# A change to a kernel

A Trainium2 kernel in Tile. Each change is traced through the code before it is run; then its result is given, and at the end why.

## The inputs

From the reference program:

~~~python
D_MODEL = 2048
BATCH = 1
SEQ = 256
DEPTH = 1
RWKV_WIDTH = D_MODEL // 2
RWKV_HEAD_DIM = 64
RWKV_HEADS = RWKV_WIDTH // RWKV_HEAD_DIM
DECAY_LORA = max(32, int(round(1.8 * RWKV_WIDTH ** 0.5 / 32)) * 32)
AAA_LORA = max(32, int(round(1.8 * RWKV_WIDTH ** 0.5 / 32)) * 32)
GATE_LORA = max(32, int(round(0.6 * RWKV_WIDTH ** 0.8 / 32)) * 32)
RWKV_COLS = 3 * RWKV_WIDTH + DECAY_LORA + AAA_LORA + GATE_LORA
RWKV_SPLITS = (RWKV_WIDTH, 2 * RWKV_WIDTH, 3 * RWKV_WIDTH,
               3 * RWKV_WIDTH + DECAY_LORA, 3 * RWKV_WIDTH + DECAY_LORA + AAA_LORA)
GN_EPS = 64e-5
L2_EPS = 1e-12
POOL_WIDTH = D_MODEL // 2
POOL_WINDOWS = (2, 4, 8, 16)
POOL_GROUPS = len(POOL_WINDOWS)
POOL_GROUP_DIM = POOL_WIDTH // POOL_GROUPS
IN_COLS = RWKV_COLS + POOL_WIDTH + 2 * D_MODEL
IN_SPLITS = (RWKV_COLS, RWKV_COLS + POOL_WIDTH, RWKV_COLS + POOL_WIDTH + D_MODEL)
D_FF = int(math.ceil(8 * D_MODEL / 3 / 256)) * 256
MACARON_WEIGHT = 0.5
NORM_EPS = 1e-6
def setup_inputs(seed: int = 0) -> dict:
    key = jax.random.key(seed)
    ks = iter(jax.random.split(key, 40))
    L, D, W = DEPTH, D_MODEL, RWKV_WIDTH
    def nrm(shape, scale):
        return jax.random.normal(next(ks), shape, jnp.float32) * scale
    def gain(shape):
        return 1.0 + nrm(shape, 0.1)
    return {
        'x': nrm((BATCH, SEQ, D), 1.0),
        'ln_ffn1_pre': gain((L, D)),
        'ln_ffn1_post': gain((L, D)),
        'ffn1_gate': nrm((L, D, D_FF), D ** -0.5),
        'ffn1_up': nrm((L, D, D_FF), D ** -0.5),
        'ffn1_down': nrm((L, D_FF, D), D_FF ** -0.5),
        'ln_mix_pre': gain((L, D)),
        'ln_mix_post': gain((L, D)),
        'w_in': nrm((L, D, IN_COLS), D ** -0.5),
        'rwkv_mu': jax.random.uniform(next(ks), (L, RWKV_COLS), jnp.float32),
        'rwkv_w0': jax.random.uniform(next(ks), (L, W), jnp.float32, -6.0, -0.5),
        'rwkv_w2': nrm((L, DECAY_LORA, W), 0.1),
        'rwkv_a0': nrm((L, W), 0.3),
        'rwkv_a2': nrm((L, AAA_LORA, W), 0.1),
        'rwkv_g2': nrm((L, GATE_LORA, W), GATE_LORA ** -0.5),
        'rwkv_k_k': 0.85 + nrm((L, W), 0.1),
        'rwkv_k_a': gain((L, W)),
        'rwkv_r_k': nrm((L, RWKV_HEADS, RWKV_HEAD_DIM), 0.1),
        'rwkv_gn_w': gain((L, W)),
        'rwkv_gn_b': nrm((L, W), 0.01),
        'w_proj_a': nrm((L, W, D), W ** -0.5),
        'pool_w': nrm((L, POOL_GROUPS, POOL_GROUP_DIM, POOL_GROUP_DIM), POOL_GROUP_DIM ** -0.5),
        'pool_scale': gain((L, POOL_WIDTH)),
        'w_proj_b': nrm((L, POOL_WIDTH, D), POOL_WIDTH ** -0.5),
        'w_out': nrm((L, D, D), D ** -0.5),
        'ln_ffn2_pre': gain((L, D)),
        'ln_ffn2_post': gain((L, D)),
        'ffn2_gate': nrm((L, D, D_FF), D ** -0.5),
        'ffn2_up': nrm((L, D, D_FF), D ** -0.5),
        'ffn2_down': nrm((L, D_FF, D), D_FF ** -0.5),
    }
def setup_inputs(seed=0):
    import zlib
    import numpy as np
    out = dict(_drawn_inputs(seed))
    spreads = {}
    factors = {'rwkv_w2': 3.902, 'rwkv_gn_b': 8.0}
    for name, (base, spread) in spreads.items():
        noise = np.random.default_rng([zlib.crc32(name.encode()), seed]).standard_normal(out[name].shape)
        drawn = base * np.exp(spread * noise) if base else spread * noise
        out[name] = jnp.asarray(drawn.astype(out[name].dtype))
    for name, factor in factors.items():
        out[name] = (out[name] * factor).astype(out[name].dtype)
    return out
~~~

## The kernel

This version passes the check below. Parts that the changes do not touch are left out, as marked.

~~~python
import heapq
import itertools
import math
from collections import deque
from contextlib import ExitStack, contextmanager
import concourse.bacc as bacc
import concourse.bass as bass
import concourse.tile as tile
from concourse import mybir
from concourse.masks import make_identity
F32 = mybir.dt.float32
F32R = mybir.dt.float32r
# ... lines 13 to 16 left out
P = 128
D = 2048
S = 256
DFF = 5632
NKD = D // P
NKF = DFF // P
# ... lines 23 to 25 left out
C = 64
NCH = S // C
RCOLS = 3360
POOL_WINDOWS = (2, 4, 8, 16)
NORM_EPS = 1e-6
GN_EPS = 64e-5
# ... lines 32 to 38 stand in the diff
ENDS = 3, 0, 1, 2
TRAIL = 16
# ... lines 41 to 54 stand in the diff
HOLD = 3e5
MIX_DMA = 2
# ... lines 57 to 65 left out
class Op:
    __slots__ = ("eng", "fn", "a", "k", "pace", "dur", "preds", "succs", "dl", "nom",
# ... lines 68 to 74 stand in the diff
    def __getattr__(s, name):
        fn = getattr(s.real, name)
        return lambda *a, **k: s.plan.add(s.key, name, fn, a, k)
# ... lines 78 to 82 left out
RUN = 16
COLD = 4800.0
# ... lines 85 to 91 stand in the diff
        nc = s.real
# ... lines 93 to 99 stand in the diff
        s.gpsimd = Engine(s, "POOL", nc.gpsimd)
        s.sync = Engine(s, "SP", nc.sync)
    def track(s, ap, tag):
        i = s.tiles[ap.tensor.name] = TileInfo()
        i.tag, i.left, i.slot, i.writes, i.reads = tag, 0, None, [], []
        i.psum, i.lock = tag in ("mm", "pt"), None
        i.seq = s.order[tag] = s.order.get(tag, -1) + 1
        return ap
    def tile(s, shape, dt, tag, name, pool, bufs):
        s.tags[tag] = bufs
# ... lines 110 to 115 stand in the diff
        i = s.tiles.get(t.name)
        if i is None:
# ... lines 118 to 148 left out
        o.i, o.nom, o.stream, o.lag = len(s.ops), s.clk, s.stream, s.lag
        o.preds, o.succs, o.tiles, o.new = set(), [], [], []
# ... lines 151 to 187 left out
        o.psum = [i for i in o.tiles if i.psum]
# ... lines 189 to 193 left out
        psum = any(getattr(s.tiles.get(x.tensor.name), "psum", False) for x in w + r)
# ... lines 195 to 269 left out
    def simulate(s):
# ... lines 271 to 273 left out
        free = dict.fromkeys(engines, 0.0)
        slots = {t: deque(range(n)) for t, n in s.tags.items()}
        turn = dict.fromkeys(s.tags, 0)
# ... lines 277 to 291 left out
        prog, cfg, held, lanes = 0.0, (0, 0), None, []
        def can(o):
# ... lines 294 to 300 stand in the diff
                    few = len(slots["u"]) <= SPARE
                    if q and o.stream != "chain" and few and q[0].nom <= o.nom < q[0].nom + HOLD:
                        return False
                    if q and o.stream == "chain" and len(slots["u"]) <= SPARE2 \
# ... lines 305 to 328 left out
        def go(o):
            nonlocal done, dma, tab, prog, cfg
            e = o.eng
            if o.stream == "main" and e == "PE":
                prog = o.nom
# ... lines 334 to 341 stand in the diff
                    pace, dur = pace + SWITCH, dur + SWITCH
                cfg = o.cfg
# ... lines 344 to 446 left out
    def emit(s):
# ... lines 448 to 464 left out
        with s.tc.manual_schedule():
            for o in order:
                ins = o.fn(*[real(x) for x in o.a], **{n: real(x) for n, x in o.k.items()})
                for i in o.tiles:
# ... lines 469 to 475 left out
                    for b in before:
                        s.tc.add_manual_dep(ins.ins, b.ins.name, info, reason="slot")
                    users[o.eng if not o.nbytes else o.i] = ins
class Block:
    def __init__(s, tc, ctx):
        s.tc = tc
        s.real = real = tc.nc
        E = ctx.enter_context
        s.n = 0
        s.after = []
        s.cp = E(tc.tile_pool(name="cp", bufs=1))
        s.wp = E(tc.tile_pool(name="wp", bufs=1))
        s.up = E(tc.tile_pool(name="up", bufs=1))
        s.tp = E(tc.tile_pool(name="tp", bufs=1))
        s.sp = E(tc.tile_pool(name="sp", bufs=1))
        s.cx = itertools.count()
        s.dp = E(tc.tile_pool(name="dp", bufs=1, space=bass.MemoryType.DRAM))
# ... lines 493 to 498 stand in the diff
        real.gpsimd.memset(s.mhalf, -0.5)
    def nm(s, p):
        s.n += 1
        return f"{p}_{s.n}"
    def tile(s, pool, shape, dt, tag, p, bufs):
        return s.plan.tile(shape, dt, tag, s.nm(p), pool, bufs)
    def const(s, shape, name, dt=F32):
        return s.plan.track(s.cp.tile(list(shape), dt, tag=name, name=name), "c_" + name)
    def unit(s, shape=(P, 1024), dt=F32, p="u"):
        return s.tile(s.up, shape, dt, "u", p, NUNITS)
    def tmp(s, p="t"):
        return s.tile(s.tp, [P, 512], F32, "t", p, TB)
# ... lines 511 to 514 left out
    def psum(s, p="pt"):
# ... lines 516 to 519 left out
        return s.plan.track(s.dp.tile(list(shape), F32, tag=name, name=name), "dram")
    @contextmanager
    def set(s, **k):
        old = {n: getattr(s.plan, n) for n in k}
        for n, v in k.items():
            setattr(s.plan, n, v)
        yield
        for n, v in old.items():
            setattr(s.plan, n, v)
    def raw(s, own=False):
        if own:
            return s.unit(p="w32")
        return s.tile(s.wp, [P, 1024], F32, "w32", "w32", W32_BUFS)
    def pair_HL(s, hold=False):
        if hold:
            return s.unit(dt=F32R, p="kH"), s.unit(dt=F32R, p="kL")
        return (s.tile(s.wp, [P, 1024], F32R, "wH", "wH", WS_BUFS),
                s.tile(s.wp, [P, 1024], F32R, "wL", "wL", WS_BUFS))
    def get_w(s, w, j, n, c0, cw, own=False):
        w32 = s.raw(own)
# ... lines 540 to 543 left out
    def two(s, w32, j, n, cw, hold=False):
        wH, wL = s.pair_HL(hold)
# ... lines 546 to 549 left out
    def split(s, v, H, L):
        s.nc.scalar.copy(H, v)
        s.nc.vector.tensor_tensor(out=L, in0=v, in1=H.bitcast(F32), op=ALU.subtract)
    def load_w(s, w, k0, nk, c0, cw, hold=False):
# ... lines 554 to 560 left out
        w32 = s.raw(True)
        wH, wL = s.pair_HL(True)
# ... lines 563 to 567 left out
        nc.tensor.matmul(ps, aH, bH, start=start, stop=False, **k)
        nc.tensor.matmul(ps, aH, bL, start=False, stop=False, **k)
        return nc.tensor.matmul(ps, aL, bH, start=False, stop=stop, **k)
    def gemm_tok(s, w, c0, at, KT, evac, lead=False, trail=False, xs=None, cw=512):
        pss = [s.bank() for _ in range(2)]
# ... lines 573 to 600 left out
    def by_half(s, w, c0, k0, k1, do, keep, done=None, between=None):
# ... lines 602 to 609 left out
                done(h)
    def sums(s, x, out):
# ... lines 612 to 638 stand in the diff
        def get(k, n):
            w32[k] = (n, s.get_w(w, k, n, c0, 512, own=True))
        def split(k):
            n, t = w32[k]
            keep(s.two(t, k, n, 512))
        ps = s.bank("warm")
        for _ in range(WARM):
            s.nc.tensor.transpose(ps[:, :P], s.ident, s.ident)
        seq = itertools.count()
# ... lines 648 to 684 left out
    def T_at(T):
        return lambda k: (T[k // 4][0][:, k % 4], T[k // 4][1][:, k % 4])
    def transpose_split(s, src, T, j, h, gT=None, stream="side"):
        nc = s.nc
# ... lines 689 to 695 stand in the diff
            gs = [gT[:, j * 4 + i:j * 4 + i + 1] for i in range(4)]
            for i, g in enumerate(gs):
                nc.scalar.activation(out=dH[:, i], in_=ps[:, i], func=AF.Copy, scale=g)
            for i, g in enumerate(gs):
                nc.vector.scalar_tensor_tensor(out=dL[:, i], in0=ps[:, i], scalar=g,
                                               in1=dH[:, i].bitcast(F32), op0=ALU.mult,
# ... lines 702 to 736 stand in the diff
    def raw4(s, k, wf, cf, wl, cl):
        va, vb = [s.raw().rearrange("p (a c) -> p a c", a=2) for _ in range(2)]
        for dst, kk, w, c0 in ((va[:, 0], k, wl, cl), (vb[:, 0], k, wf, cf),
# ... lines 740 to 751 stand in the diff
class Columns:
    def __init__(s, blk, wf, cf, wl, cl, at, KT, sm, quads, bank, apart=None):
        s.b, s.wf, s.cf, s.wl, s.cl, s.at, s.KT, s.sm = blk, wf, cf, wl, cl, at, KT, sm
        s.quads, s.new, s.apart = quads, bank, apart
# ... lines 756 to 758 left out
        s.left = dict(f0=std + n, f1=std, l0=std + n, l1=std + n)
# ... lines 760 to 763 left out
        s.banks, s.t4 = {}, {}
    def mul(s, b, x, wt, stop=False):
        s.left[b] -= 1
        new = b not in s.banks
        if new:
            s.banks[b] = (s.apart if b[0] == "p" else s.new)(b)
        s.b.mm3(s.banks[b], *x, *wt, new, stop or s.left[b] == 0,
                skip_group_check=True)
    def rows(s, k, h):
        xH, xL = s.at(k)
        return xH[:, h * P:h * P + P], xL[:, h * P:h * P + P]
    def pair(s, k, b):
        w, c0 = (s.wf, s.cf) if b == "f" else (s.wl, s.cl)
        for i, wH, wL in s.b.load_w(w, k, 2, c0, 512):
            for h in range(2):
                s.mul(f"{b}{h}", s.rows(i, h), (wH, wL))
    def early(s, k):
        q = s.b
        V = q.nc.vector
        va, vb = q.raw4(k, s.wf, s.cf, s.wl, s.cl)
        t13 = q.unit((P, 2, 512), F32, "t13")
# ... lines 785 to 792 stand in the diff
        end = k == s.quads[-1]
        s.mul("l0", s.rows(k, 0), b11, end)
        s.mul("f1", S_[1], t2, end)
        s.mul("f0", S_[0], t1, end)
        s.mul("l1", S_[2], t3, end)
    def late(s, k):
        q = s.b
        vc = q.raw().rearrange("p (a c) -> p a c", a=2)
# ... lines 801 to 810 stand in the diff
        u0, s2, p5 = [q.tmp(n) for n in ("u0", "s2", "p5")]
        A.copy(u0, b["l0"])
        A.copy(p5, b["f0"])
        V.tensor_tensor(out=b["f1"], in0=b["f1"], in1=u0, op=ALU.add)
        A.copy(s2, b["f1"])
        V.tensor_tensor(out=b["f0"], in0=b["f0"], in1=s2, op=ALU.add)
        V.tensor_tensor(out=b["l1"], in0=b["l1"], in1=s2, op=ALU.add)
        V.tensor_tensor(out=b["f1"], in0=b["l1"], in1=p5, op=ALU.add)
    def quad(s, k):
        q = s.b
        V = q.nc.vector
        va, vb = q.raw4(k, s.wf, s.cf, s.wl, s.cl)
        t13 = q.unit((P, 2, 512), F32, "t13")
        V.tensor_tensor(out=t13, in0=va, in1=vb[:, :1].to_broadcast([P, 2, 512]),
                        op=ALU.subtract)
        b11, b22 = q.halves(va)
        V.tensor_tensor(out=vb[:, 0], in0=va[:, 0], in1=t13[:, 1], op=ALU.add)
        t4 = q.tmp("t4")
# ... lines 829 to 835 stand in the diff
        s.mul("p5", S_[0], t1)
        s.mul("p7", S_[2], t3)
        s.mul("p6", S_[1], t2)
        end = k == s.quads[-1]
        s.mul("l0", s.rows(k + 1, 0), b21, end)
        s.mul("l1", s.rows(k + 1, 1), t4, end)
    def merge(s):
        q, b = s.b, s.banks
        A, V = q.nc.scalar, q.nc.vector
        add = lambda o, x, y: V.tensor_tensor(out=o, in0=x, in1=y, op=ALU.add)
# ... lines 846 to 857 left out
class Kernel(Block):
    def block_seq(s, J, N, ev):
        own = []
        nf = len(J.rest)
        lates = list(J.quads)
        for i, k in enumerate(J.rest):
            own.append(lambda k=k: J.pair(k, "f"))
            while lates and (i >= 1 or i == nf - 2):
                k2 = lates.pop(0)
                own.append(lambda k=k2: J.late(k))
                if i < nf - 2:
                    break
        own.append(lambda: ev("f"))
        for k in J.rest:
            own.append(lambda k=k: J.pair(k, "l"))
        if N and N.quads:
            n, m = len(N.quads), len(own)
            a = FIRST if J.quads == [] else 0.0
            pos = [round((a + (1 - a) * (i + 0.5) / n) * (m - 3)) for i in range(n)]
            for i in reversed(range(n)):
                items = [lambda k=N.quads[i]: N.early(k)]
                if i == n - 1:
                    items.append(N.join)
                own[pos[i]:pos[i]] = items
        for fn in own:
            fn()
# ... lines 884 to 914 stand in the diff
        s.gemm_tok(wg, 0, at, NKD, hold(0), lead=True, xs=xs)
        if xs:
            xs[3]()
        ev("f", pss[0])
        s.gemm_tok(wu, 0, at, NKD, hold(1))
        ev("l", pss[1])
# ... lines 921 to 927 stand in the diff
                              su, [2 * i for i in range(quads[b])],
                              s.psum if b % 2 else s.bank)
        for b in range(1, nb):
# ... lines 931 to 938 stand in the diff
            t = s.tmp("rb")
            s.nc.vector.tensor_copy(t[:, :P], rs[h].to_broadcast([P, P]))
            with s.set(stream="side"):
# ... lines 942 to 965 stand in the diff
            quads = list(J.quads)
            def col(b):
                for h in range(2):
                    ev(c + (b == "l"), h, J.banks[f"{b}{h}"])
# ... lines 970 to 973 left out
            stop = KT - (min(TRAIL, KT - 2 * nq) if c else 0)
            seq = [(k, "f") for k in J.rest] + [(k, "l") for k in J.rest if k < stop]
            for i, (k, b) in enumerate(seq):
                J.pair(k, b)
# ... lines 978 to 984 stand in the diff
                        if i + 1 < len(J.rest) and c:
                            J.plus("l")
                            done["q"] = True
                        if i + 1 > len(J.rest):
# ... lines 989 to 1011 left out
    def post(s, gpost, fac, resid, emit, reload, last=False):
# ... lines 1013 to 1068 left out
    def next_pre(s, gT):
        nc, n = s.nc, {}
        uT = s.new_T(4)
        ss = [s.small(4, "ss2") for _ in range(2)]
        rs = [s.small(1, "rs", bufs=8) for _ in range(2)]
        def square(h, c, ap):
            with s.set(lag=8000.0):
                s.sumsq(ap, ss[h][:, c:c + 1])
                if c == ENDS[-1]:
                    s.rstd(ss[h], D, rs[h])
# ... lines 1079 to 1085 stand in the diff
                    n[h] = 0
                s.nc.vector.transpose(
                    out=T1[h].rearrange("p (q c k t) -> p c k q t", q=4, k=4,
                                           t=32)[:, c - EDGE],
# ... lines 1090 to 1096 stand in the diff
                                for t in s.T_at(uT)(j)]
                        g, o = gT()[:, j:j + 1], v[:, j // 4 - EDGE, j % 4]
                        nc.scalar.activation(out=H, in_=o, func=AF.Copy, scale=g)
                        nc.vector.scalar_tensor_tensor(out=L, in0=o, scalar=g,
# ... lines 1101 to 1104 left out
    def tok(s, w, c0, at, KT, evac):
        pss = [s.bank() for _ in range(2)]
        for k0 in range(0, KT, 4):
            for k, wH, wL in s.load_w(w, k0, min(4, KT - k0), c0, 512):
                xH, xL = at(k)
                for h in range(2):
                    s.mm3(pss[h], xH[:, h * P:h * P + P], xL[:, h * P:h * P + P], wH, wL,
                          k == 0, k == KT - 1)
        for h in range(2):
            evac(h, pss[h])
    def pairs(s, w, cols, at, KT, kh, evacs):
        pss = [[s.bank() for _ in range(2)] for _ in cols]
# ... lines 1117 to 1128 left out
        banks = [s.bank("mc") for _ in range(0, len(blocks), 2)]
# ... lines 1130 to 1176 left out
    def shift(s, src, m, mc, outs):
        nc = s.nc
        for i, (z, out) in enumerate(zip(src, outs)):
# ... lines 1180 to 1184 left out
            nc.scalar.activation(out=one[0], in_=z, func=AF.Copy,
                                 scale=s.col["mu"][:m, mc + i:mc + i + 1])
# ... lines 1187 to 1189 left out
    def tokens(s, w, c0, cw, at, rs, ev, dma):
        nc = s.nc
        sg, T1 = [], []
        def evac(h, ps):
            sg.append(s.tmp("zt"))
            nc.scalar.activation(out=sg[h][:, :cw], in_=ps[:, :cw], func=AF.Copy, scale=rs[h])
            if dma:
                if not h:
# ... lines 1198 to 1204 stand in the diff
            v = s.carry_raw(T1[0], True)
            for j in range(0, nk, 2):
                ev(j, [v[:, i] for i in range(j, min(j + 2, nk))])
# ... lines 1208 to 1218 left out
    def mixer(s, prm, uT, rs, resid, emit, gpost, reload):
        nc = s.nc
        w_in = prm["w_in"]
        at = s.T_at(uT)
        s.setup_late()
# ... lines 1224 to 1230 stand in the diff
        lq = s.unit((P, 4, S), F32R, "lq")
        lz = [lq[:, i] for i in range(4)] + [s.const([P, S], "lgs", F32R)]
        def halves(dst, r, lows):
            nc.scalar.copy(dst, r)
            for R in lows:
                nc.vector.tensor_tensor(out=dst[R], in0=r[R], in1=dst[R].bitcast(F32),
                                        op=ALU.subtract)
# ... lines 1238 to 1277 left out
        def gb_g(c):
            sg = sgb[c] = [s.tmp("sgb"), s.tmp("sgb")]
            s.tok(w_in, GB + c * 512, at, NKD, ev_sig(lambda h: sg[h]))
        def pb_g(c):
            sg = sgb[c]
# ... lines 1283 to 1287 left out
        def pool_g(b):
            def ev_b(j, zs):
                g = len(mixes)
                mixes.append(s.unit((P, 2, 2, S), F32R, "mxT"))
                s.pool_window(POOL_WINDOWS[g], zs, mixes[g])
# ... lines 1293 to 1322 stand in the diff
            if x[0] == "l":
                s.tokens(w_in, 3 * W, 288, at, rs, ev_l, "l0" in Z_DMA)
            elif x[0] in "rkv":
# ... lines 1326 to 1330 left out
            elif x[0] == "c":
                with s.set(stream="chain", lag=0.0):
                    chain(n)
            else:
# ... lines 1335 to 1342 stand in the diff
            zp = next(s.zb)
            o = zp[:, 16:]
            if len(z.shape) > 2:
# ... lines 1346 to 1349 left out
            while st < win:
                nx = s.tmp("pl")[:, :S + 16]
# ... lines 1352 to 1384 left out
    def rwkv(s, hf, z, lz, prm, yH, yL):
        nc = s.nc
        V, A, G, T = nc.vector, nc.scalar, nc.gpsimd, nc.tensor
# ... lines 1388 to 1391 left out
        def reg(p, *shape):
            return s.unit((P, *shape), F32, p)
        ch = lambda t: t.rearrange("p i (c t) -> p i c t", c=NCH)
        fl = lambda t: t.rearrange("p i t -> p (i t)")
# ... lines 1396 to 1408 left out
        sq = reg("sq", 4, S)
# ... lines 1410 to 1412 left out
        sw = reg("sw", 4, S)
# ... lines 1414 to 1419 left out
        a = reg("aa", 4, S)
        for q in range(2):
            ps = s.psum("pa").rearrange("p (i t) -> p i t", i=2)
            lora(ps, 1, q)
# ... lines 1424 to 1437 stand in the diff
        t5 = (2, NCH, 2, C)
        BK = [reg("BK", *t5), reg("BK", *t5)]
        AR = [[reg("AR", *t5) for _ in range(2)] for _ in range(2)]
        EVp, ODp = reg("ev", 2, 4, NCH, 32), reg("od", 2, 4, NCH, 32)
        EVs, ODs = [t.rearrange("p b i c t -> p i c b t") for t in (EVp, ODp)]
        two = lambda t: t.rearrange("p i (b t) -> p i b t", b=2)
# ... lines 1444 to 1447 left out
        BKt = [reg("Bt", *t5), reg("Bt", *t5)]
        ps = s.psum("pn")
# ... lines 1450 to 1454 left out
        V.tensor_scalar(out=n1, in0=ps[:, :16], scalar1=1e-24, scalar2=None, op0=ALU.max)
# ... lines 1456 to 1461 left out
        V.transpose(out=vt.rearrange("p u g t -> p g u t"),
                    in_=v.rearrange("p i (g u t) -> p (i g) u t", u=2, t=32))
        for b in range(4):
            for u in range(2):
                o = (64 if b < 2 else 0) + u * 32
                dst = (EVp if b < 2 else ODp)[o:o + 32, b % 2]
                G.dma_start(out=dst.rearrange("p i c t -> p (i c t)"),
                            in_=vt[b * 32:b * 32 + 32, u].rearrange("p g t -> p (g t)"))
        for q in range(2):
            ps = s.psum("pk").rearrange("p (i t) -> p i t", i=2)
            for i in range(2):
                for h in range(2):
                    o = h * 512 + (2 * q + i) * P
# ... lines 1475 to 1481 stand in the diff
        V.tensor_tensor(out=fl(k2), in0=fl(k2), in1=fl(k), op=ALU.mult)
        r = z["r"]
        qb = reg("qb", 4, S)
# ... lines 1485 to 1490 left out
        V.tensor_tensor(out=fl(a), in0=fl(kk), in1=fl(a), op=ALU.mult)
# ... lines 1492 to 1554 left out
        V.transpose(out=wt, in_=Xd.unsqueeze(2).to_broadcast([P, 32, 2, 16]))
# ... lines 1556 to 1558 left out
        for kq in range(31):
            n, m = kq // 2 + 1, 31 - kq
            pr = s.rtmp("pr")[:, :n * m].rearrange("p (a b) -> p a b", a=n)
            V.tensor_tensor(out=pr, in0=wt[:, kq + 1:, kq].unsqueeze(1).to_broadcast([P, n, m]),
# ... lines 1563 to 1569 stand in the diff
        for o in (32, 0):
            V.transpose(out=tt[:, :, o:o + 32], in_=t11.rearrange("p s g -> p g s"))
        for h in range(2):
            G.memset(tt[h * 64 + 32:h * 64 + 64, :, :32], 0.0)
        ps = s.psum("pM").rearrange("p (g t) -> p g t", g=16)
# ... lines 1575 to 1581 left out
        ps = s.psum("pX").rearrange("p (g t) -> p g t", g=16)
# ... lines 1583 to 1589 left out
        def fill_g(t):
            G.dma_start(out=t[:, 0], in_=prm["g2"][:P, hs])
            for b in range(4):
# ... lines 1593 to 1599 stand in the diff
            for i in range(4):
                for R, h, ev in ((E, 0, EVs), (O, 1, ODs)):
                    T.matmul(pu[R, i].rearrange("p (b t) -> p b t", b=2),
# ... lines 1603 to 1650 left out
                            op0=ALU.mult, op1=ALU.add)
            s3 = s.small(4, "g3", bufs=2)
# ... lines 1653 to 1659 stand in the diff
                  for t in (yt, yx)]
            for t in ts:
                V.transpose(out=t, in_=src)
# ... lines 1663 to 1685 left out
def kernel_body(tc, x, ln_ffn1_pre, ln_ffn1_post, ffn1_gate, ffn1_up, ffn1_down,
# ... lines 1687 to 1691 left out
    prm = dict(w_in=w_in[0], mu=rwkv_mu[0], w0=rwkv_w0[0], w2=rwkv_w2[0], a0=rwkv_a0[0],
               a2=rwkv_a2[0], g2=rwkv_g2[0], k_k=rwkv_k_k[0], k_a=rwkv_k_a[0],
               r_k=rwkv_r_k[0].rearrange("h d -> (h d)"), gn_w=rwkv_gn_w[0],
               gn_b=rwkv_gn_b[0], pool_w=pool_w[0], pool_scale=pool_scale[0],
               w_proj_a=w_proj_a[0], w_proj_b=w_proj_b[0], w_out=w_out[0],
               ln_mix_pre=ln_mix_pre[0], ln_ffn2_pre=ln_ffn2_pre[0])
    with ExitStack() as ctx:
# ... lines 1699 to 1705 left out
        g1 = s.col["ln_ffn1_pre"]
        xT = [s.unit((P, 4, S), F32, "xT") for _ in range(4)]
        def at_tok(u):
            return lambda h, c: u[h][c // 2][:, (c % 2) * 512:(c % 2) * 512 + 512]
        uT, rs, _, square = s.next_pre(lambda: g1)
        def load(k, n):
# ... lines 1712 to 1721 left out
        def turn(k):
            H, L = s.T_at(uT)(k)
            v, g = xT[k // 4][:, k % 4], g1[:, k:k + 1]
# ... lines 1725 to 1730 stand in the diff
            for i in range(4):
                q.append(s.unit((P, 4 * S), F32, "xq"))
                nc.scalar.activation(out=q[i], in_=xT[i].rearrange("p k t -> p (k t)"),
# ... lines 1734 to 1741 left out
        def finish():
# ... lines 1743 to 1753 left out
        uT2, rs2, pre2, _ = s.next_pre(lambda: s.col["ln_mix_pre"])
# ... lines 1755 to 1763 left out
        def emit1(h, c, ap):
            pre2(h, c, ap)
# ... lines 1766 to 1772 stand in the diff
        def emit2(h, c, ap):
            pre3(h, c, ap)
# ... lines 1775 to 1777 left out
        def emit(h, c, ap, queue=nc.sync):
# ... lines 1779 to 1798 left out
def kernel(**inputs):
# ... lines 1800 to 1807 left out
    for name in _INS:
        a = _np.ascontiguousarray(inputs[name])
        arrays[f"in_{name}_dram"] = a
        args.append(nc.dram_tensor(f"in_{name}_dram", a.shape, _mybir.dt.from_np(a.dtype),
                                   kind="ExternalInput").ap())
    for name, a in laid_out(inputs):
        arrays[f"in_{name}_dram"] = a
        args.append(nc.dram_tensor(f"in_{name}_dram", a.shape, _mybir.dt.from_np(a.dtype),
                                   kind="ExternalInput").ap())
    for i, (shape, dtype) in enumerate(_OUTS):
        dt = _mybir.dt.from_np(_np.dtype(dtype))
        args.append(nc.dram_tensor(f"out_{i}_dram", shape, dt, kind="ExternalOutput").ap())
# ... lines 1820 to 1824 left out
~~~

## The check

Each version is built for the chip and then run in the instruction-level simulator with its race detector on. The run must end, and the outputs must be finite and agree with the reference within bounds. A version can fail by a data race, a semaphore race, a deadlock, NaN or inf, wrong values, a read of memory that it has not written, or a refusal by the build. The simulator fills memory that was never written with NaN and refuses most reads of bytes that still belong to an earlier tile. Tile gives a tile its slot at its first write; tiles of one tag take their slots in the order in which the code first writes them, while other ready work may be reordered; a deadlock over slots is found when the kernel is built.

## Change 1, to the kernel above

~~~diff
--- before.py
+++ after.py
@@ -32,7 +32,7 @@
 DECAY_C = math.exp(-0.5)
 W32_BUFS = 5
 WS_BUFS = 5
-NUNITS = 34
+NUNITS = 36
 STAG = 6
 LEAD = 16
 EDGE = 3
@@ -41,14 +41,13 @@
 WARM = 16
 WARM2 = 8
 TB = 6
-HB = 2
 AHEAD = 40000.0
 EASE = 2.0
-GATE1 = [0, 0, 2, 4, 3, 4, 3, 4, 3, 4, 3]
-GATE2 = [0, 0, 3, 4, 3, 4, 3, 4, 3, 4, 3]
+GATE1 = [0, 0, 3, 4, 4, 4, 4, 3, 4, 3, 4]
+GATE2 = [0, 0, 3, 4, 4, 4, 4, 3, 4, 3, 4]
 OUT_QUADS = ((2, 3, 1.0), (2, 1, 1.0))
-DOWN1 = ((8, 1, 2.4), (10, 1, 1.3))
-DOWN2 = ((8, 1, 2.4), (10, 1, 1.3))
+DOWN1 = ((9, 1, 2.2), (11, 1, 1.2))
+DOWN2 = ((9, 1, 2.2), (11, 1, 1.2))
 SCRATCH = 1024
 SPARE = 1
 SPARE2 = 4
@@ -68,7 +67,7 @@
                  "stream", "tiles", "new", "left", "ready", "start", "end", "i", "tab",
                  "nbytes", "lag", "cfg", "psum", "run")
 class TileInfo:
-    __slots__ = ("tag", "left", "slot", "seq", "writes", "reads", "psum", "dl", "home", "lock", "kind")
+    __slots__ = ("tag", "left", "slot", "seq", "writes", "reads", "psum", "dl", "home", "lock", "kind", "lent")
 class Engine:
     def __init__(s, plan, key, real):
         s.plan, s.key, s.real = plan, key, real
@@ -85,7 +84,10 @@
 SQ = 11
 STAY = 400.0
 TABLES = {AF.Exp: (0,), AF.Sigmoid: (2,), AF.Tanh: (0, 2, 18), AF.Silu: (18,)}
-IN_ORDER = ("w32", "wH", "wL", "hH", "hL")
+LENT = ("w32", "wH", "wL")
+KEEP = 6
+LEND = 9
+IN_ORDER = ("w32", "wH", "wL")
 class Plan:
     def __init__(s, tc):
         s.tc, s.real = tc, tc.nc
@@ -93,7 +95,7 @@
         s.ops, s.tiles, s.tags, s.masks = [], {}, {}, {}
         s.order = {}
         s.shadow = bacc.Bacc("TRN2", target_bir_lowering=False, num_devices=1)
-        s.clk, s.stream, s.lag, s.behind = 0.0, "main", 12000.0, None
+        s.clk, s.stream, s.lag, s.behind, s.lend = 0.0, "main", 12000.0, None, False
         s.vector = Engine(s, "DVE", nc.vector)
         s.scalar = Engine(s, "ACT", nc.scalar)
         s.tensor = Engine(s, "PE", nc.tensor)
@@ -110,6 +112,7 @@
         t = s.track(s.shadow.dram_tensor(name, tuple(shape), dt).ap(), tag)
         s.tiles[name].home = pool, list(shape), dt
         s.tiles[name].kind = name.rsplit("_", 1)[0]
+        s.tiles[name].lent = s.lend and tag in LENT
         return t
     def region(s, ap):
         t = ap.tensor
@@ -294,7 +297,11 @@
             for i in o.new:
                 if i.slot is not None:
                     continue
-                if not slots[i.tag] or (i.tag in IN_ORDER and turn[i.tag] != i.seq):
+                if i.tag in IN_ORDER and turn[i.tag] != i.seq:
+                    return False
+                if not slots[i.tag]:
+                    if i.lent and len(slots["u"]) > KEEP:
+                        continue
                     return False
                 if i.tag == "u" and len(slots["u"]) <= max(SPARE, SPARE2):
                     q = streams.get("chain")
@@ -334,8 +341,10 @@
             o.start = now
             for i in o.new:
                 if i.slot is None:
+                    turn[i.tag] += 1
+                    if not slots[i.tag]:
+                        i.tag, i.home = "u", (s.units, *i.home[1:])
                     i.slot = slots[i.tag].popleft()
-                    turn[i.tag] += 1
             pace, dur = o.pace, o.dur
             if e == "PE":
                 if o.cfg != cfg:
@@ -493,6 +502,7 @@
         s.pm = E(tc.tile_pool(name="pm", bufs=1, space=PSUM))
         s.pt = E(tc.tile_pool(name="pt", bufs=1, space=PSUM))
         s.nc = s.plan = Plan(tc)
+        s.plan.units = s.up
         s.ident = s.const([P, P], "ident")
         make_identity(real, s.ident)
         s.mhalf = s.const([P, 16], "mhalf")
@@ -612,27 +622,19 @@
         nc = s.nc
         V = nc.vector
         fl = lambda t: t.rearrange("p a b t -> p (a b t)")
-        a11, a21 = x[:, :, 0, :P], x[:, :, 0, P:]
-        a12, a22 = x[:, :, 1, :P], x[:, :, 1, P:]
+        (a11, a21), (a12, a22) = [[x[:, :, b, h] for h in range(2)] for b in range(2)]
         f = s.unit((P, 4, 2, P), F32, "sf")
-        V.scalar_tensor_tensor(out=f[:, 0], in0=a21, scalar=-1.0, in1=a22, op0=ALU.mult,
+        g = f if len(x.shape) < 6 else f.rearrange("p m a (i t) -> p m a i t", i=4)
+        V.scalar_tensor_tensor(out=g[:, 0], in0=a21, scalar=-1.0, in1=a22, op0=ALU.mult,
                                op1=ALU.subtract)
-        V.scalar_tensor_tensor(out=f[:, 1], in0=f[:, 0], scalar=-1.0, in1=a11,
+        V.scalar_tensor_tensor(out=g[:, 1], in0=g[:, 0], scalar=-1.0, in1=a11,
                                op0=ALU.mult, op1=ALU.subtract)
-        V.tensor_tensor(out=f[:, 2], in0=a11, in1=a21, op=ALU.subtract)
-        V.tensor_tensor(out=f[:, 3], in0=a12, in1=f[:, 1], op=ALU.subtract)
+        V.tensor_tensor(out=g[:, 2], in0=a11, in1=a21, op=ALU.subtract)
+        V.tensor_tensor(out=g[:, 3], in0=a12, in1=g[:, 1], op=ALU.subtract)
         fH, fL = [s.unit((P, 4, 2, P), F32R, n_) for n_ in ("sH", "sL")]
         s.split(fl(f), fl(fH), fl(fL))
         for i in range(2):
             out.append([(fH[:, m, i], fL[:, m, i]) for m in range(4)])
-    def sums_of(s, T, out):
-        xH, xL = T
-        x = s.unit((P, 2, 2, S), F32, "sx")
-        s.nc.vector.tensor_tensor(out=x.rearrange("p a b t -> p (a b t)"),
-                                  in0=xH.bitcast(F32).rearrange("p k t -> p (k t)"),
-                                  in1=xL.bitcast(F32).rearrange("p k t -> p (k t)"),
-                                  op=ALU.add)
-        s.sums(x, out)
     def head(s, w, c0, KT, do, keep, xs):
         load, turn, square = xs[:3]
         w32 = {}
@@ -689,7 +691,7 @@
         with s.set(stream=stream):
             ps = s.psum("tr").rearrange("p (k t) -> p k t", k=4)
             for i in range(4):
-                last = nc.tensor.transpose(ps[:, i], src[:, i * P:(i + 1) * P], s.ident)
+                last = nc.tensor.transpose(ps[:, i], src[:, i], s.ident)
         dH = T[j][0][:, :, h * P:h * P + P]
         dL = T[j][1][:, :, h * P:h * P + P]
         if gT is not None:
@@ -702,35 +704,46 @@
                                                op1=ALU.subtract)
             return last
         s.split(ps, dH, dL)
-    def turn(s, T1, h, src, flat=False):
-        to = "p (h q k t) -> p h k q t" if flat else "p (q h k t) -> p h k q t"
-        s.nc.vector.transpose(out=T1.rearrange(to, q=4, h=2, t=32)[:, h],
+    def turn(s, T1, h, src):
+        s.nc.vector.transpose(out=T1.rearrange("p (h q k t) -> p h k q t", q=4, h=2,
+                                               t=32)[:, h],
                               in_=src.rearrange("p (k q t) -> p k q t", q=4, t=32))
+    def turned(s, src):
+        T1 = s.unit(p="T1")
+        s.nc.vector.transpose(
+            out=T1.rearrange("p (q m t) -> p m q t", q=4, t=32),
+            in_=src.rearrange("p k h (q t) -> p (k h) q t", q=4))
+        return T1
+    @staticmethod
+    def by4(ps):
+        return ps.rearrange("p (k c) -> p k c", k=4)
     def carry_raw(s, T1, flat=False):
         nc = s.nc
         m = T1.shape[1]
-        x = s.unit((P, 1024), F32, "x32")[:, :m]
         n = 2 if flat else 1
         d = s.dram((n * P, m // n), f"cx{next(s.cx)}")
         nc.sync.dma_start(out=d.rearrange("(h p) c -> p h c", h=n) if flat else d,
                           in_=T1.rearrange("p (h c) -> p h c", h=n) if flat else T1)
+        if flat:
+            return s.fetch(d, m, 8).rearrange("p (b k t) -> p k b t", b=8, t=32)
+        return s.fetch(d, m, 4), d
+    def fetch(s, d, m, n):
+        x = s.unit((P, 1024), F32, "x32")[:, :m]
         for q in range(4):
-            nc.sync.dma_start(
-                out=x[q * 32:q * 32 + 32].rearrange("s (i c) -> s i c", i=4 * n),
+            s.nc.sync.dma_start(
+                out=x[q * 32:q * 32 + 32].rearrange("s (i c) -> s i c", i=n),
                 in_=d.rearrange("(i s) (q c) -> q s i c", s=32, q=4)[q])
-        if flat is None:
-            return x
-        if flat:
-            return x.rearrange("p (b k t) -> p k b t", b=8, t=32)
-        return x.rearrange("p (i h k t) -> p k h i t", i=4, h=2, k=4)
-    def carry(s, T1, T, j=None):
-        v = s.carry_raw(T1)
+        return x
+    def carry(s, T1, T, raws, j=None):
+        x, d = s.carry_raw(T1)
         if j is None:
             T.extend(s.new_T(1))
             j = -1
-        for h in range(2):
-            H, L = [t.rearrange("p k (h i t) -> p k h i t", h=2, i=4)[:, :, h] for t in T[j]]
-            s.split(v[:, :, h], H, L)
+        raws.append(lambda: s.fetch(d, 1024, 4).rearrange("p (i a b h t) -> p a b h i t",
+                                                          i=4, a=2, b=2, h=2))
+        H, L = [t.rearrange("p k (h c) -> p (k h) c", h=2)
+                .rearrange("p m (i t) -> p i m t", i=4) for t in T[j]]
+        s.split(x.rearrange("p (i m t) -> p i m t", i=4, t=32), H, L)
     def sumsq(s, src, acc):
         s.nc.scalar.activation(out=s.rtmp("junk").bitcast(mybir.dt.bfloat16), in_=src,
                                func=AF.Square, accum_out=acc)
@@ -740,12 +753,9 @@
                                (va[:, 1], k + 1, wf, cf), (vb[:, 1], k + 1, wl, cl)):
             s.nc.sync.dma_start(out=dst, in_=w[kk * P:kk * P + P, c0:c0 + 512])
         return va, vb
-    def halves(s, v, tag=None):
+    def halves(s, v):
         m = v.shape[1]
-        if tag:
-            wH, wL = [s.tile(s.wp, [P, 512], F32R, tag + n, tag + n, HB) for n in "HL"]
-        else:
-            wH, wL = s.pair_HL()
+        wH, wL = s.pair_HL()
         H, L = [t[:, :m * 512].rearrange("p (a c) -> p a c", a=m) for t in (wH, wL)]
         s.split(v, H, L)
         return [(H[:, i], L[:, i]) for i in range(m)]
@@ -785,8 +795,11 @@
         V.tensor_tensor(out=t13, in0=va, in1=vb[:, :1].to_broadcast([P, 2, 512]),
                         op=ALU.subtract)
         V.tensor_tensor(out=va[:, 1], in0=va[:, 0], in1=t13[:, 1], op=ALU.add)
-        t4 = s.t4[k] = q.tmp("t4")
-        V.tensor_tensor(out=t4, in0=vb[:, 1], in1=va[:, 1], op=ALU.subtract)
+        i = s.quads.index(k)
+        if i % 2 == 0:
+            s.t4[i] = q.unit((P, 2, 512), F32, "t4")
+        V.tensor_tensor(out=s.t4[i - i % 2][:, i % 2], in0=vb[:, 1], in1=va[:, 1],
+                        op=ALU.subtract)
         b11, t2 = q.halves(va)
         t1, t3 = q.halves(t13)
         S_ = s.sm[k // 2]
@@ -801,10 +814,12 @@
         for i, (w, c0) in enumerate(((s.wf, s.cf), (s.wl, s.cl))):
             q.nc.sync.dma_start(out=vc[:, i], in_=w[k * P + P:k * P + 2 * P, c0:c0 + 512])
         b22, b21 = q.halves(vc)
-        t4, = q.halves(s.t4[k].unsqueeze(1), "h")
+        i = s.quads.index(k)
+        if i % 2 == 0:
+            s.h4 = q.halves(s.t4[i][:, :min(2, len(s.quads) - i)])
         s.mul("f0", s.sm[k // 2][3], b22)
         s.mul("l0", s.rows(k + 1, 0), b21)
-        s.mul("l1", s.rows(k + 1, 1), t4)
+        s.mul("l1", s.rows(k + 1, 1), s.h4[i % 2])
     def join(s):
         q, b = s.b, s.banks
         A, V = q.nc.scalar, q.nc.vector
@@ -829,7 +844,9 @@
         V.tensor_tensor(out=t4, in0=vb[:, 1], in1=vb[:, 0], op=ALU.subtract)
         t1, t3 = q.halves(t13)
         t2, b21 = q.halves(vb)
-        t4, = q.halves(t4.unsqueeze(1), "h")
+        h4 = q.unit((P, 2, 512), F32R, "h4")
+        q.split(t4, h4[:, 0], h4[:, 1])
+        t4 = h4[:, 0], h4[:, 1]
         S_ = s.sm[k // 2]
         s.mul("p1", s.rows(k, 0), b11)
         s.mul("f0", S_[3], b22)
@@ -884,31 +901,27 @@
         ev("l")
     def ffn(s, wg, wu, wd, uT, rs, gpost, resid, emit, reload, quads, downs, xs=None):
         nc = s.nc
-        hT, sm = [], []
+        hT, raws = [], []
         at = s.T_at(uT)
         nb = NKF // 4
-        def evac(r, T1, banks):
-            sig = [None, None]
+        def evac(r, banks):
+            sig = []
             def ev(c, pss=None):
+                if c == "f":
+                    sig.append(s.unit((P, 4, 2, P), F32, "sg"))
                 for h in range(2):
-                    ps = pss[h] if pss else banks[f"{c}{h}"]
+                    ps, sg = s.by4(pss[h] if pss else banks[f"{c}{h}"]), sig[0][:, :, h]
                     if c == "f":
-                        sig[h] = s.tmp("sg")
-                        nc.scalar.activation(out=sig[h], in_=ps, func=AF.Silu, scale=r[h])
-                        continue
-                    if isinstance(r[h], float):
-                        nc.vector.tensor_tensor(out=sig[h], in0=ps, in1=sig[h], op=ALU.mult)
+                        nc.scalar.activation(out=sg, in_=ps, func=AF.Silu, scale=r[h])
+                    elif isinstance(r[h], float):
+                        nc.vector.tensor_tensor(out=sg, in0=ps, in1=sg, op=ALU.mult)
                     else:
-                        nc.vector.scalar_tensor_tensor(out=sig[h], in0=ps, scalar=r[h],
-                                                       in1=sig[h], op0=ALU.mult,
-                                                       op1=ALU.mult)
-                    if not T1:
-                        T1.append(s.unit(p="T1"))
-                    s.turn(T1[0], h, sig[h])
+                        nc.vector.scalar_tensor_tensor(out=sg, in0=ps, scalar=r[h], in1=sg,
+                                                       op0=ALU.mult, op1=ALU.mult)
                 if c == "l":
-                    s.carry(T1[0], hT)
+                    s.carry(s.turned(sig[0]), hT, raws)
             return ev
-        ev = evac(rs, [], None)
+        ev = evac(rs, None)
         pss = [], []
         def hold(i):
             return lambda h, ps: pss[i].append(ps)
@@ -921,7 +934,7 @@
         rb = s.rtmp("rsb")
         s.spread(rs, rb)
         su = []
-        nT = s.normed(uT, rb, su, max(quads))
+        nT = s.normed(uT, rb, su, max(quads), xs and xs[4])
         jobs = {}
         for b in range(1, nb):
             jobs[b] = Columns(s, wg, b * 512, wu, b * 512, s.T_at(nT) if b > 1 else at, NKD,
@@ -931,8 +944,10 @@
             J = jobs[b]
             while s.after and b == 3:
                 s.after.pop(0)()
-            s.block_seq(J, jobs.get(b + 1), evac([1.0, 1.0] if b > 1 else rs, [], J.banks))
-        s.down(wd, s.T_at(hT), NKF, s.post(gpost, 0.5, resid, emit, reload, xs is None), hT, sm,
+            with s.set(lend=b < LEND):
+                s.block_seq(J, jobs.get(b + 1),
+                            evac([1.0, 1.0] if b > 1 else rs, J.banks))
+        s.down(wd, s.T_at(hT), NKF, s.post(gpost, 0.5, resid, emit, reload, xs is None), raws,
                downs)
     def spread(s, rs, out):
         for h in range(2):
@@ -942,24 +957,28 @@
                 ps = s.psum("rb")
                 s.nc.tensor.transpose(ps[:, :P], t[:, :P], s.ident)
             s.nc.scalar.copy(out[:, h * P:h * P + P], ps[:, :P])
-    def normed(s, uT, rb, su, most):
+    def normed(s, uT, rb, su, most, raw=None):
         nc = s.nc
         V = nc.vector
         nT = s.new_T(len(uT))
         fl = lambda t: t.rearrange("p k t -> p (k t)")
         for i in range(len(uT)):
             (uH, uL), (nH, nL) = uT[i], nT[i]
-            x = s.unit((P, 4, S), F32, "nx")
-            with s.set(behind=s.late):
-                V.tensor_tensor(out=fl(x), in0=fl(uH).bitcast(F32), in1=fl(uL).bitcast(F32),
-                                op=ALU.add)
+            if raw:
+                x = raw(i)
+            else:
+                x = s.unit((P, 4, S), F32, "nx")
+                with s.set(behind=s.late):
+                    V.tensor_tensor(out=fl(x), in0=fl(uH).bitcast(F32),
+                                    in1=fl(uL).bitcast(F32), op=ALU.add)
             V.tensor_tensor(out=x, in0=x, in1=rb.unsqueeze(1).to_broadcast([P, 4, S]),
                             op=ALU.mult)
             s.split(fl(x), fl(nH), fl(nL))
             if i < (most + 1) // 2:
-                s.sums(x.rearrange("p (a b) t -> p a b t", a=2), su)
+                s.sums(x.rearrange("p (a b) (h t) -> p a b h t", a=2, h=2), su)
         return nT
-    def down(s, wd, at, KT, ev, hT, sm, plan):
+    def down(s, wd, at, KT, ev, raws, plan):
+        sm = []
         for c, (nq, first, step) in ((0, plan[0]), (2, plan[1])):
             J = Columns(s, wd, c * 512, wd, c * 512 + 512, at, KT, sm,
                         [2 * i for i in range(nq)], s.bank, s.psum)
@@ -978,7 +997,7 @@
                 if quads and i + 1 >= first + step * (nq - len(quads)):
                     k = quads.pop(0)
                     if 2 * len(sm) <= k:
-                        s.sums_of(hT[len(sm) // 2], sm)
+                        s.sums(raws[len(sm) // 2](), sm)
                     J.quad(k)
                     if not quads:
                         J.merge()
@@ -1079,7 +1098,7 @@
         T1 = {}
         def emit(h, c, ap):
             if c < EDGE:
-                s.transpose_split(ap, uT, c, h, gT())
+                s.transpose_split(s.by4(ap), uT, c, h, gT())
             else:
                 if h not in T1:
                     T1[h] = s.unit(p="T1")[:, :(4 - EDGE) * 512]
@@ -1090,7 +1109,7 @@
                     in_=ap.rearrange("p (k q t) -> p k q t", q=4, t=32))
                 n[h] += 1
                 if n[h] == 4 - EDGE:
-                    x = s.carry_raw(T1[h], None)
+                    x, _ = s.carry_raw(T1[h])
                     v = x.rearrange("p (i c k t) -> p c k i t", i=4, k=4, t=32)
                     for j in range(4 * EDGE, 16):
                         H, L = [t[:, h * P:h * P + P].rearrange("p (i t) -> p i t", i=4)
@@ -1198,7 +1217,7 @@
                     T1.append(s.unit(p="T1")[:, :nk * S])
                 if cw < nk * P:
                     nc.gpsimd.memset(sg[h][:, cw:nk * P], 0.0)
-                s.turn(T1[0], h, sg[h][:, :nk * P], True)
+                s.turn(T1[0], h, sg[h][:, :nk * P])
         nk = -(-cw // P)
         s.gemm_tok(w, c0, at, NKD, evac, cw=cw)
         if dma:
@@ -1224,7 +1243,9 @@
         sgb0 = s.unit((P, 2, 512), F32, "sgb0")
         def ev_sig(dst):
             def ev(h, ps):
-                nc.scalar.activation(out=dst(h), in_=ps, func=AF.Sigmoid, scale=rs[h])
+                o = dst(h)
+                nc.scalar.activation(out=o, in_=ps if len(o.shape) < 3 else s.by4(ps),
+                                     func=AF.Sigmoid, scale=rs[h])
             return ev
         GA, GB = RCOLS + W, RCOLS + W + D
         s.gemm_tok(w_in, GB, at, NKD, ev_sig(lambda h: sgb0[:, h]), lead=True)
@@ -1293,30 +1314,26 @@
             s.tokens(w_in, RCOLS + b * 512, 512, at, rs, ev_b, POOL_DMA[b])
         sga = []
         def ga_g(c):
-            sg = s.unit((P, 2, 512), F32, "sga")
+            sg = s.unit((P, 4, 2, P), F32, "sga")
             sga.append(sg)
-            s.tok(w_in, GA + c * 512, at, NKD, ev_sig(lambda h: sg[:, h]))
+            s.tok(w_in, GA + c * 512, at, NKD, ev_sig(lambda h: sg[:, :, h]))
         def at_a(k):
             return yT[k // 4][0][:, k % 4], yT[k // 4][1][:, k % 4]
         mT = s.new_T(4)
         mbs = {}
+        raws = []
         def ev_pa(c):
-            T1 = []
             def ev(h, ps):
                 if h == 0:
                     mbs[c] = s.unit((P, 2, 512), F32, "mb")
                     nc.sync.dma_start(out=mbs[c], in_=msp[c])
-                sg = sga[c][:, h]
-                nc.vector.tensor_tensor(out=sg, in0=ps, in1=sg, op=ALU.mult)
-                nc.vector.tensor_tensor(out=sg, in0=sg, in1=mbs[c][:, h], op=ALU.add)
+                sg = sga[c][:, :, h]
+                nc.vector.tensor_tensor(out=sg, in0=s.by4(ps), in1=sg, op=ALU.mult)
+                nc.vector.tensor_tensor(out=sg, in0=sg, in1=s.by4(mbs[c][:, h]), op=ALU.add)
                 if c >= MIX_DMA:
                     s.transpose_split(sg, mT, c, h)
-                    return
-                if not h:
-                    T1.append(s.unit(p="T1"))
-                s.turn(T1[0], h, sg)
-                if h:
-                    s.carry(T1[0], mT, c)
+                elif h:
+                    s.carry(s.turned(sga[c]), mT, raws, c)
             return ev
         for x in MIX_ORDER.split():
             n = int(x[1])
@@ -1335,8 +1352,8 @@
                 {"B": gb_g, "b": pb_g, "A": ga_g}[x[0]](n)
         for c in range(4):
             s.gemm_tok(prm["w_proj_a"], c * 512, at_a, NKW, ev_pa(c))
-        s.down(prm["w_out"], s.T_at(mT), NKD, s.post(gpost, 1.0, resid, emit, reload), mT,
-               [], OUT_QUADS)
+        s.down(prm["w_out"], s.T_at(mT), NKD, s.post(gpost, 1.0, resid, emit, reload), raws,
+               OUT_QUADS)
     def pool_window(s, win, zs, mxT):
         nc = s.nc
         for i, z in enumerate(zs):
@@ -1424,14 +1441,14 @@
             for i in range(2):
                 A.activation(out=a[:, 2 * q + i], in_=ps[:, i], func=AF.Sigmoid,
                              bias=col("a0", 2 * q + i))
-        pc = reg("pc", 4, S)
+        pc = sw
         one = s.mask[:, 1, C - 1:].to_broadcast([P, C])
         for i in range(4):
             for c in range(0, S, C):
                 V.tensor_tensor_scan(out=pc[:, i, c:c + C], data0=one, data1=sw[:, i, c:c + C],
                                      initial=0.0, op0=ALU.mult, op1=ALU.add)
         lam = reg("lm", 4, S)
-        ilam = reg("il", 4, S)
+        ilam = pc
         A.activation(out=fl(lam), in_=fl(pc), func=AF.Exp, scale=-DECAY_C)
         A.activation(out=fl(ilam), in_=fl(pc), func=AF.Exp, scale=DECAY_C)
         E, O = slice(0, 64), slice(64, 128)
@@ -1475,7 +1492,7 @@
                     T.transpose(ps[:, i, h * P:h * P + P], nbf[:, o:o + P], s.ident)
             V.tensor_tensor(out=kk[:, 2 * q:2 * q + 2], in0=kk[:, 2 * q:2 * q + 2], in1=ps,
                             op=ALU.mult)
-        k2 = reg("k2", 4, S)
+        k2 = sq
         for i in range(4):
             A.activation(out=k2[:, i], in_=a[:, i], func=AF.Identity, scale=col("k_a", i),
                          bias=col("oka", i))
@@ -1563,7 +1580,7 @@
                             in1=tw[:, :n, kq:kq + 1].to_broadcast([P, n, m]), op=ALU.mult)
             V.tensor_tensor(out=tw[:, :n, kq + 1:], in0=tw[:, :n, kq + 1:], in1=pr,
                             op=ALU.add)
-        tt = reg("tt", 16, C)
+        tt = BK[1].rearrange("p i c j t -> p (i c j) t")
         t11 = T3[:, :512].rearrange("p (s g) -> p s g", g=16)
         m1 = Z[:, 512:].rearrange("p (g t) -> p g t", g=16)
         V.transpose(out=t11, in_=tw)
@@ -1593,7 +1610,8 @@
                 G.dma_start(out=t[b * 32:b * 32 + 32, 1], in_=prm["g2"][P:, hs])
         gH, gL = s.split_w(fill_g)
         A.copy(gH[64:, 1], gL[64:, 1].bitcast(F32))
-        yn = reg("yn", 4, NCH, C)
+        yn = BK[0].rearrange("p i c j t -> p (i c j t)").rearrange("p (i c t) -> p i c t", i=4,
+                                                                   c=NCH)
         v4 = lambda ps: ps[:, :256].rearrange("p (i t) -> p i t", i=4)
         for c in range(NCH):
             pu = v4(s.psum("pU"))
@@ -1653,7 +1671,8 @@
             G.tensor_tensor(out=s3, in0=s2, in1=s.mhalf[:, :4], op=ALU.pow)
             V.tensor_tensor(out=yc, in0=yc, in1=s3.unsqueeze(2).to_broadcast([P, 4, C]),
                             op=ALU.mult)
-        yt, yx = reg("yt", 4, S), reg("yx", 4, S)
+        yt, yx = [t.rearrange("p i c j t -> p (i c j t)").rearrange("p (i t) -> p i t", i=4)
+                  for t in BKt]
         for q in range(2):
             src = yn[:, 2 * q:2 * q + 2].rearrange("p i c (b t) -> p (i c b) t", t=32)
             ts = [t[:, 2 * q:2 * q + 2].rearrange("p i (g t) -> p (i g) t", t=32)
@@ -1725,6 +1744,12 @@
             nc.scalar.activation(out=H, in_=v, func=AF.Copy, scale=g)
             nc.vector.scalar_tensor_tensor(out=L, in0=v, scalar=g, in1=H.bitcast(F32),
                                            op0=ALU.mult, op1=ALU.subtract)
+        def scaled(i):
+            with s.set(behind=s.late):
+                for k in range(4):
+                    nc.scalar.activation(out=xT[i][:, k], in_=xT[i][:, k], func=AF.Copy,
+                                         scale=g1[:, 4 * i + k:4 * i + k + 1])
+            return xT[i]
         sq = []
         def squares():
             q = []
@@ -1766,7 +1791,7 @@
             nc.gpsimd.dma_start(out=hsp[0, h, :, c * 512:c * 512 + 512], in_=ap)
         s.ffn(ffn1_gate[0], ffn1_up[0], ffn1_down[0], uT, rs, ln_ffn1_post[0],
               at_tok(xr), emit1, load_to(xr, lambda h: x[0, h * P:h * P + P]),
-              GATE1, DOWN1, (load, turn, squares, finish))
+              GATE1, DOWN1, (load, turn, squares, finish, scaled))
         uT3, rs3, pre3, _ = s.next_pre(lambda: s.col["ln_ffn2_pre"])
         h1 = [[s.unit(p="h1") for _ in range(2)] for _ in range(2)]
         h2 = [[s.unit(p="h2") for _ in range(2)] for _ in range(2)]
~~~

### Trace

1. The hunks in order.
 - Constants: `NUNITS` 34 to 36; `HB` removed; GATE and DOWN counts change.
 - `TileInfo.lent`, `LENT`, `KEEP`, `LEND`: a `w32`/`wH`/`wL` tile may take a `u` slot.
 - `sums`: accepts 5-D or 6-D `x`; `sums_of` goes.
 - `transpose_split`: indexes `src[:, i]`. `turn`, `turned`, `carry_raw`, `fetch`, `carry`: new layouts, and `raws` closures.
 - `halves`: loses `hH`/`hL`. `early`/`late` pair `t4` in units; `quad` uses an `h4` unit.
 - `evac`: one `sg` unit of (P,4,2,P).
 - `normed`: may take `scaled(i)`.
 - `down`: takes `raws`.
 - Mixer: `sga` becomes (P,4,2,P).
 - `rwkv`: aliases `pc`, `ilam`, `k2`, `tt`, `yn`, `yt`, `yx` onto older units.

2. Space. A unit is 1024 fp32, 4 KiB per partition, so two more cost 8 KiB. The removed `[P, 512]` F32R tiles were 2 KiB each, two tags by `HB = 2`, which is 8 KiB. The sum does not move, so this closes.

3. Does the new transpose put elements in the right place? `turned` reads `src` as (m=(k h), q, t) and writes `T1` as (q, m, t). Because VectorE transposes 32×32 blocks, `T1[32i+s, q, m, t] = src[32i+t, m, 32q+s]`. `fetch(d, 1024, 4)` has c=256 and gives `x[32q+s, i, m, t] = d[32i+s, q, m, t]`. So partition 32q+s is feature 32q+s of tile k, half h, token 32i+t. `carry` views T[j] as (k h), then `p i m t`, and `x` as `p (i m t)`. For m=5, k=2 and h=1 land at column 128+32i+t of tile 2. This agrees.

4. Other `carry_raw` callers. Tokens: `turn` writes `(h q k t)`, the form formerly selected by `True`. `d` is (256, m/2) and `fetch(d, m, 8)` splits 256 rows into 8×32, as `4 * n` did. `next_pre`: m=512, n=4, c=128, and the returned pair is unpacked as `x, _`. Both close.

5. Does `sums` pair the right quarters? A raw view is `p a b h i t`, so `x[:, :, b, h]` is [P,2,4,32], matching `g[:, m]` from `(i t)`. For `normed` it is [P,2,128] against f. The names `(a11, a21), (a12, a22)` take b=0 with h=0,1, then b=1, as the old slices did. Three free dimensions were already used by the old `carry` split's subtraction on VectorE; `scalar_tensor_tensor` receives the same number, and the Trainium skill gives three 3-D patterns for one VectorE layout, not named as this one. `g[:, m]` is also contiguous.

6. Are there enough `raws`? FFN has 11 blocks, hence 11 closures, each holding its own `d`. DOWN's first pass has quads k=0..16. At k=16, `2 * len(sm) <= k` holds with len 8, so `raws[4]` runs and len becomes 10. The second pass ends at k=20 and calls `raws[5]`. The mixer appends for c=0,1 only; its quads are k=0,2, needing only `raws[0]`. Each closure reads `d` after `carry` wrote it, through a tracked DRAM tile. Closed.

7. Do all quads fit? First pass: `seq` is 44-18=26 long and the last quad falls at 1+2.2·8=18.6. Second: `seq` is 11+3=14 long, the last at 1+1.2·10=13, after the `"l"` switch at 11. Gates: max 4 makes `su` hold 2·2=4 entries, so `sm[k//2]` at k=6 is index 3.

8. `early`/`late` pairing. With three quads, i=0 makes t4[0], i=1 writes its half 1, i=2 makes t4[2] and writes half 0. `late` at i=0 splits t4[0][:, :2]; i=1 reads `s.h4[1]`; i=2 splits `[:, :1]`, so unwritten half 1 is not read. All `early` calls of a block are issued in the preceding `block_seq`. Can h4 starve `wH`? It keeps one slot of 5 across the pairs and `early` calls that separate two `late` calls. An `early` takes two pairs, a pair one, and PE frees these as it consumes them. Four slots remain, so no cycle appears.

9. Lending. `can` tests the turn first, then skips the empty-slot refusal when more than 6 units are free. `go` increments the turn on the old tag, then sets `i.tag, i.home = "u"`, and pops a unit. A [P,1024] 4-byte tile fits a unit exactly. Is the released slot returned to the right list? The release and emit bodies are left out; the tag itself has been rewritten, so a release keyed on it goes to `u`. `plan.units` is set in `Block.__init__`, and `home[0]` becomes that pool. `set(lend=...)` finds an attribute initialized to False. Lending stops at `KEEP`, leaving units for others.

10. `evac`. `"f"` appends one unit and writes both halves through `by4`; `"l"` multiplies in place and `turned` reads all of it. Both `rs` and 1.0 paths write both halves. The PSUM operand is the only PSUM input. In `quad`, `h4[:, 0]` and `h4[:, 1]` are both written by `split` before `l1` reads them.

11. `scaled`. `turn(k)` forms H and L from v·g, so uH+uL equals x·g; scaling xT by the same column gives the same `x`. Are earlier readers of xT disturbed? `turn` and `squares` are recorded earlier in program order, so the write is a tracked overwrite. `normed` then multiplies by rb. Values agree.

12. Mixer. `ev_sig` uses `by4` only for 3-D destinations; `sgb0[:, h]` and `sgb` stay 2-D. `sga[c][:, :, h]` is [P,4,128]; for c ≥ 2 `src[:, i]` is [P,128]. For c < 2, `turned` runs at h=1, after both halves are written.

13. `rwkv` aliases. The scan reads `sw[:, i, c:c+C]` and writes the same slice in stream order, so each element is read before replacement. `lam` reads pc before `ilam` overwrites it in place. `k2 = sq` is written after the norm reduction in `pn`. `tt` has (2·4·2)=16 groups of 64, the same shape; its `memset` and transposes cover it. `yn` flattens 1024 as (4, 4, 64). `yt`/`yx` are written after the chunk loop. Do later readers still want sw, pc, BK or BKt? Those spans are partly left out; the printed lines show none, and same-tile ordering is tracked, so only a stale-value reader in an omitted line could harm.

14. Weighing. Layouts, counts and space all agree by hand, and no certain fault was met. The riskiest new access is the DRAM re-read by `raws` into a 6-D view; step 3's index identity and step 5's matching slices close it. What remains is the reuse of BK and sw past omitted lines, and slot exhaustion under lending. The forecast is a pass.

Verdict before the run: it passes the check (chance of passing: 80 in 100).

### Result

The version was refused by the build.

~~~text
AssertionError: scalar_tensor_tensor: in0 lowers to [[1024, 128], [128, 2], [256, 4], [1, 32]], which has 3 free dimensions of more than one element; the compiler back end takes at most two besides the partition dimension (contiguous dimensions merge: slice or rearrange the operand so that they do, or issue one scalar_tensor_tensor per outer index) (the compiler back end: "ScalarTensorTensor instruction requires 2D or 3D inputs")
  line 1846, in kernel: kernel_body(tc, *args)
  line 1807, in kernel_body: s.plan.emit()
  line 476, in emit: ins = o.fn(*[real(x) for x in o.a], **{n: real(x) for n, x in o.k.items()})
~~~

## Trying a fix

The build refuses a `scalar_tensor_tensor` whose `in0` has three free dimensions, since that instruction takes two. `fetch` returns `(i a b h t)` rows with steps 256, 128, 64, 32 and 1. The closures in `raws` view them as `p a b h i t`, so in `sums` the slice `a21` keeps a `[128, 2]`, i `[256, 4]` and t `[1, 32]`, the message's pattern. None merge. Step 5 counted these three dimensions but carried over what the old split's `tensor_tensor` was allowed. The change's new view, fed to the unchanged operation, set it off. The second `scalar_tensor_tensor` has the same slip in `in1=a11`. A repair can give each `scalar_tensor_tensor` at most two free dimensions; issuing both per `a` keeps the DRAM layout and `raws`. Other printed `scalar_tensor_tensor` calls have at most two.

~~~diff
--- before.py
+++ after.py
@@ -626,8 +626,9 @@
         f = s.unit((P, 4, 2, P), F32, "sf")
         g = f if len(x.shape) < 6 else f.rearrange("p m a (i t) -> p m a i t", i=4)
-        V.scalar_tensor_tensor(out=g[:, 0], in0=a21, scalar=-1.0, in1=a22, op0=ALU.mult,
-                               op1=ALU.subtract)
-        V.scalar_tensor_tensor(out=g[:, 1], in0=g[:, 0], scalar=-1.0, in1=a11,
-                               op0=ALU.mult, op1=ALU.subtract)
+        for a in [slice(None)] if g is f else range(2):
+            V.scalar_tensor_tensor(out=g[:, 0, a], in0=a21[:, a], scalar=-1.0,
+                                   in1=a22[:, a], op0=ALU.mult, op1=ALU.subtract)
+            V.scalar_tensor_tensor(out=g[:, 1, a], in0=g[:, 0, a], scalar=-1.0,
+                                   in1=a11[:, a], op0=ALU.mult, op1=ALU.subtract)
         V.tensor_tensor(out=g[:, 2], in0=a11, in1=a21, op=ALU.subtract)
         V.tensor_tensor(out=g[:, 3], in0=a12, in1=g[:, 1], op=ALU.subtract)
~~~

With `a` fixed, each raw operand is `[256, 4]`, `[1, 32]`, and the output's i and t merge, so the limit holds. Both values of `a` are written before `g[:, 0]` and `g[:, 1]` are read whole, and the 5-D path keeps its single instruction. No tile is added. The two `tensor_tensor` calls still take three free dimensions, which the old split also did. The emission stopped early, so a later refusal or a stale alias in `rwkv` could still show; a pass is more likely. Chance of passing: 77 in 100.

The patched version passed the check.

The patch cures the fault: the build takes the split calls in `sums` and the outputs stay within bounds, though the patched version was not run on a chip. The pass also shows the remaining `tensor_tensor` views accepted. It adds one instruction for each of the two `scalar_tensor_tensor` calls on the 6-D view, so two calls become four. The lending and the `rwkv` aliases ran only as part of the whole, so neither was tested alone.

## Why change 1 failed

The rule that decides the case comes from the message: `scalar_tensor_tensor` takes at most two free dimensions after merging, whatever `tensor_tensor` accepts. Before the change `sums_of` built a contiguous (P, 2, 2, S) unit, so each quarter had two free dimensions. `normed` still passes such a view, and its slices stay legal.

On a chip. The build refuses this version, so no program exists and nothing reaches a chip.

The trace in hindsight. Step 5 went wrong. It counted the dimensions of `x[:, :, b, h]` correctly as [P,2,4,32], then closed on "`scalar_tensor_tensor` receives the same number", borrowing the old `carry` split. That split issues `nc.scalar.copy` and `nc.vector.tensor_tensor`, not `scalar_tensor_tensor`. The step even noted that the 3-D layout was "not named as this one", and closed without a limit for this instruction.

The printed diff showed the warning: the old slices, such as `x[:, :, 0, P:]`, had two free dimensions, so the change gave this instruction a third. Writing out the steps would have shown that a and i cannot merge in the order of the view; the limit itself stands in the message.

Step 14 repeated the error: it called the 6-D view the riskiest access and closed it with step 5's matching slices, which show where the elements go, not that the instruction takes the view. The trace named no fault of its own. The recounts in steps 2 and 6 hold. The `rwkv` aliases and the lending stay in the patched version, which passes.

To carry over. When a change feeds an operand through a new rearranged view, write out each operand's steps and counts after merging, and check them against the limit of that very instruction: `scalar_tensor_tensor` takes at most two free dimensions where `tensor_tensor` was accepted with three.
